# A change to a kernel

A Trainium2 kernel in Tile for eight cores. Each change is traced through the code before it is run; then its result is given, and at the end why.

## The inputs

From the reference program:

~~~python
D_MODEL = 2048
BATCH = 1
SEQ = 256
DEPTH = 1
CTX_LEN = 256
GRID_W = 64
GLA_HEADS = 4
GLA_V_WIDTH = D_MODEL // 2
GLA_K_WIDTH = GLA_V_WIDTH // 2
GLA_HEAD_K = GLA_K_WIDTH // GLA_HEADS
GLA_HEAD_V = GLA_V_WIDTH // GLA_HEADS
GLA_GATE_RANK = 16
GLA_GATE_TEMP = 16.0
GLA_CHUNK = 64
HY_WIDTH = D_MODEL // 2
HY_EMB_DIM = 33
HY_FILTER_HIDDEN = 64
HY_N_INNER = 2
HY_FAST_DECAY = 0.3
HY_SLOW_DECAY = 1.5
HY_DECAY_TARGET = 1e-2
FFN_HIDDEN = ((8 * D_MODEL // 3 + 255) // 256) * 256
NORM_EPS = 1e-6
IN_SIZES = (GLA_K_WIDTH, GLA_K_WIDTH, GLA_V_WIDTH, GLA_GATE_RANK, GLA_GATE_RANK,
            GLA_V_WIDTH, 3 * HY_WIDTH, 2 * D_MODEL)
IN_WIDTH = sum(IN_SIZES)
IN_OFFSETS = tuple(sum(IN_SIZES[:i + 1]) for i in range(len(IN_SIZES) - 1))
CTX_COL_START = IN_SIZES[0]
CTX_COL_END = sum(IN_SIZES[:5])
kernel_name = "hybrid_gla_hyena_dit_layer"
~~~

The reference program's inputs, by name, type and shape, before any split over the cores:

~~~text
x: bfloat16 [1, 256, 2048]
c: bfloat16 [1, 2048]
ctx: bfloat16 [1, 256, 2048]
c_ctx: bfloat16 [2048]
w_ada: bfloat16 [1, 2048, 12288]
b_ada: bfloat16 [1, 12288]
norm_pre_mix: bfloat16 [1, 2048]
norm_post_mix: bfloat16 [1, 2048]
norm_pre_ffn: bfloat16 [1, 2048]
norm_post_ffn: bfloat16 [1, 2048]
w_in: bfloat16 [1, 2048, 10272]
gla_wg_f: bfloat16 [1, 16, 512]
gla_bg_f: bfloat16 [1, 512]
gla_wg_b: bfloat16 [1, 16, 512]
gla_bg_b: bfloat16 [1, 512]
gla_norm: bfloat16 [1, 256]
hy_short_w: bfloat16 [1, 3, 3072]
hy_short_b: bfloat16 [1, 3072]
hy_emb_w: bfloat16 [1, 33, 64]
hy_emb_b: bfloat16 [1, 64]
hy_mlp_w: bfloat16 [1, 2, 64, 64]
hy_mlp_b: bfloat16 [1, 2, 64]
hy_freq: bfloat16 [1, 3, 64]
hy_out_w: bfloat16 [1, 64, 2048]
hy_skip: bfloat16 [1, 1024]
p_gla: bfloat16 [1, 1024, 2048]
p_hy: bfloat16 [1, 1024, 2048]
w_out: bfloat16 [1, 2048, 2048]
ffn_gate: bfloat16 [1, 2048, 5632]
ffn_up: bfloat16 [1, 2048, 5632]
ffn_down: bfloat16 [1, 5632, 2048]
~~~

## The kernel

This version passes the check below. Parts that the changes do not touch are left out, as marked.

~~~python
import math
import ml_dtypes
import numpy as np
from concourse import bass, mybir
AF = mybir.ActivationFunctionType
OP = mybir.AluOpType
BF = mybir.dt.bfloat16
F32 = mybir.dt.float32
EPS = 1e-6
RING = ("core_a", "core_b", "hbm")
def input_shard_spec():
    return {
        "p_gla": (None, None, RING),
        "p_hy": (None, None, RING),
        "w_out": (None, RING, None),
        "ffn_gate": (None, None, RING),
        "ffn_up": (None, None, RING),
        "ffn_down": (None, RING, None),
    }
CB_ID, CB_ONE, CB_C, CB_S, CB_ST = 0, 128, 256, 768, 1280
CB_MF, CB_MB, CB_3F, CB_3B, CB_LF, CB_LB = 1792, 2048, 2304, 2432, 2560, 2688
CB_N = 2816
# ... lines 23 to 37 left out
    same = (j // 64) == (i // 64)
# ... lines 39 to 53 left out
    cf = np.zeros((128, 16), np.float32)
# ... lines 55 to 57 left out
    cf[0, 2] = 0.0
# ... lines 59 to 63 left out
    cf[0, 8] = 1.0 / 512
    return cf
def const_z():
    L = 256
    t = np.linspace(0.0, 1.0, L, dtype=np.float32)[:, None]
    w = (2.0 * math.pi / L) * np.arange(L, dtype=np.float32)[:, None]
    fr = np.linspace(1e-4, 15, 16, dtype=np.float32)[None, :]
    z = np.concatenate([t, np.cos(fr * w), -np.sin(fr * w)], axis=-1)
    return np.ascontiguousarray(z.T.astype(np.float32))
def const_delta():
    return np.abs(np.linspace(math.log(0.3) / 1e-2, math.log(1.5) / 1e-2, 1024, dtype=np.float32)).reshape(1, 1024)
def kernel(tc, ins, outs):
    nc = tc.nc
    V, A, G, T, S = nc.vector, nc.scalar, nc.gpsimd, nc.tensor, nc.sync
# ... lines 78 to 88 left out
    ):
        def P(shape, dt=F32, name="pt"):
            return ps.tile(shape, dt, tag="pt", name=name)
        def W():
            return wp.tile([128, 16, 256], BF, tag="w8", name="w8")
        def Q(name):
            return qp.tile([128, 5632], BF, tag="q", name=name)
        def X(name):
            return xp.tile([128, 2048], BF, tag="x", name=name)
        def B1(shape, dt=BF, name="b1"):
            return b1p.tile(shape, dt, tag="b", name=name)
        def T2(shape, dt=F32, name="t2"):
            return t2p.tile(shape, dt, tag="t", name=name)
        queued = []
        def bulk(out, in_, depth=3, after=None):
            i = S.dma_start(out=out, in_=in_)
            if len(queued) >= depth:
                tc.add_manual_dep(i.ins, queued[-depth].ins.name,
                                  mybir.DependencyInfo(mybir.DependencyClass.Sync, mybir.DependencyReason.DATA),
                                  reason="few bulk loads in flight")
            queued.append(i)
            if after is not None:
                tc.add_manual_dep(i.ins, after.ins.name, mybir.DependencyInfo(mybir.DependencyClass.Sync, mybir.DependencyReason.DATA),
                                  reason="an exchange goes first")
        def wload(src, after=None):
            t = W()
            for k in (0, 8):
                bulk(t[:, k:k + 8, :], src[:, k:k + 8, :], after=after)
            return t
        r0 = sb.tile([128, 8, 8], F32, name="r0")
        r0b = sb.tile([128, 8, 8], F32, name="r0b")
        rx = sb.tile([128, 8, 512], BF, name="rx")
        rc = sb.tile([128, 8, 512], BF, name="rc")
        r1 = sb.tile([128, 8, 512], BF, name="r1")
        def halves(t):
            f = t[:].rearrange("p a b -> p (a b)")
            return [f[:, a * 2048:(a + 1) * 2048].rearrange("p (s n) -> p s n", s=8) for a in range(2)]
        r2, r3, r5 = halves(rc), halves(rx), halves(r1)
        r4 = r2
        with tc.collective(replica_groups=groups, sems=14, shared_outs=[r0[:], r0b[:], rx[:], rc[:], r1[:]]) as cc:
            sems = iter(cc.sems)
            def allgather(dst, src):
                k = next(sems)
                n = cc.remote_dma_broadcast_einops(dst, src, remote_sem=k, repeat="R p f -> S p R f")
                cc.wait_inc(k, n, acquire=[dst])
            def alltoall(dst, src):
                k = next(sems)
                n = cc.remote_dma_broadcast_einops(dst, src, remote_sem=k, rearrange="R p S f -> S p R f")
                cc.wait_inc(k, n, acquire=[dst])
            cst = sb.tile([32, 128], BF, name="cst")
            A.dma_start(out=cst[0:16, :], in_=ins["c"][0].rearrange("(r d) -> r d", d=128))
            A.dma_start(out=cst[16:32, :], in_=ins["c_ctx"][:].rearrange("(r d) -> r d", d=128))
            cbt = nc.inline_tensor(const_bf16(), name="cb_tab")
            cb = sb.tile([128, CB_N], BF, name="cb")
# ... lines 143 to 145 left out
            hyw = sb.tile([64, 64 * 3], BF, name="hyw")
            hyr = sb.tile([8, 64], BF, name="hyr")
            cf = sb.tile([128, 16], F32, name="cf")
            zt = sb.tile([33, 256], F32, name="zt")
# ... lines 150 to 162 left out
            wi = ins["w_in"][0].rearrange("(k p) n -> p k n", p=128)
            def load_ada(j, after=None):
                return wload(wa[:, :, bass.ds(spid * 256 + j * 2048, 256)], after)
            ada = {0: load_ada(0), 1: load_ada(1)}
            rows = lambda ap: ap.rearrange("(r d) -> r d", d=128)
            va = sb.tile([32, 128], BF, name="va")
            vst = sb.tile([128, 128], BF, name="vst")
            G.dma_start(out=va[16:28, :], in_=ins["b_ada"][0].rearrange("(j r d) -> j r d", j=6, d=128)[:, bass.ds(gpid * 2, 2), :])
            G.dma_start(out=va[0:16, :], in_=rows(ins["norm_pre_mix"][0]))
            wg = sb.tile([33, 256], BF, name="wg")
# ... lines 173 to 184 left out
            wlr = sb.tile([128, 16, 32], BF, name="wlr")
# ... lines 186 to 190 left out
            epst = sb.tile([128, 1], F32, name="epst")
# ... lines 192 to 195 left out
            cT = sb.tile([128, 16, 2], BF, name="cT")
# ... lines 197 to 199 left out
            rs = sb.tile([64, 4], F32, name="rs")
# ... lines 201 to 216 left out
            MAGIC = 12582912.0
            def mlp(i, hprev):
# ... lines 219 to 227 left out
                hnext = T2([64, 256]) if i < 2 else sb.tile([64, 256], BF, name="hd2")
# ... lines 229 to 234 left out
            vta = sb.tile([128, 28], F32, name="vta")
            V.tensor_copy(vta[:], pva[:])
            pm = P([128, 8])
            m0 = sb.tile([128, 8], F32, name="m0")
# ... lines 239 to 246 left out
            hywf = sb.tile([64, 192], F32, name="hywf")
# ... lines 248 to 251 left out
            hbf = sb.tile([64, 8], F32, name="hbf")
            V.tensor_copy(hbf[:, 0:6], pb[:, 0:6])
            def warm(n):
                pt = P([128, 512])
                for _ in range(n):
                    T.matmul(pt[:], lhsT=ident, rhs=ada[0][:, 0:2, :].rearrange("p a b -> p (a b)"), start=True, stop=True)
# ... lines 258 to 262 left out
            for n, off in ((0, sh * 128 + st * 5152 + st * sh * 128), (1, sh * 128 + 512 + st * 4768 + st * sh * 128)):
                for k in (0, 8):
                    bulk(w0[:, k:k + 8, n * 128:(n + 1) * 128], wi[:, k:k + 8, bass.ds(off, 128)])
            bulk(cb[:, 256:CB_MF], cbt[:, 256:CB_MF])
            w2 = wload(wi[:, :, bass.ds(sh * 256 + 2080 + st * 2048, 256)])
            wm = [wload(wi[:, :, bass.ds(spid * 256 + 6176 + i * 2048, 256)]) for i in range(2)]
            wpj = W()
            bulk(wpj[:, 0:8, :], ins["p_gla"][0].rearrange("(k p) n -> p k n", p=128))
            bulk(wpj[:, 8:16, :], ins["p_hy"][0].rearrange("(k p) n -> p k n", p=128))
            G.dma_start(out=cf[:], in_=nc.inline_tensor(const_f32(), name="cf_tab")[:, :])
            allgather(rc[:], sc[:].rearrange("p k t -> p (k t)"))
            outw = sb.tile([64, 512], BF, name="outw")
            G.dma_start(out=outw[:].rearrange("p (a n) -> p a n", a=2), in_=ins["hy_out_w"][0].rearrange("k (a n) -> k a n", a=2)[:, :, bass.ds(gh * 256, 256)])
            delta = sb.tile([128, 256], F32, name="delta")
            G.dma_start(out=delta[:], in_=nc.inline_tensor(const_delta(), name="delta_tab")[:, bass.ds(gh * 256, 256)].broadcast_to([128, 256]))
            hmt = np.zeros((8, 1), np.float32)
            hmt[4:] = 1.0
            hmask = sb.tile([128, 1], BF, name="hmask")
            G.dma_start(out=hmask[:], in_=nc.inline_tensor(hmt.astype(ml_dtypes.bfloat16), name="hm_tab")[bass.ds(gpid, 1), :].broadcast_to([128, 1]))
            r0v = r0[:].rearrange("p s (j k c) -> p j c s k", j=2, k=2)
            amod = sb.tile([128, 2, 16], F32, name="amod")
            smod = sb.tile([128, 2, 16], F32, name="smod")
            for c in range(2):
                V.scalar_tensor_tensor(amod[:, c, :].rearrange("p (s k) -> p s k", k=2), r0v[:, 1, c], 1.0,
                                       vta[:, 0:16].rearrange("p (s k) -> p s k", k=2), OP.add, OP.mult)
                V.tensor_copy(smod[:, c, :].rearrange("p (s k) -> p s k", k=2), r0v[:, 0, c])
            hc = Q("cxT")[:, 0:4096].rearrange("p (k t) -> p k t", k=16)
            hx = Q("xT")[:, 0:4096].rearrange("p (k t) -> p k t", k=16)
            ada[2] = load_ada(2)
            fw = [ins[k][0].rearrange("(k p) n -> p k n", p=128) for k in ("ffn_gate", "ffn_up")]
            def load_ffn(g, a):
                t = Q("wgu")[:].rearrange("p (k n) -> p k n", k=16)
                for k in (0, 8):
                    bulk(t[:, k:k + 8, :], fw[a][:, k:k + 8, g * 352:(g + 1) * 352])
                return t
            wgu = [[load_ffn(0, 0), load_ffn(0, 1)], None]
            def modulate(dst, src, c):
                v = src[:].rearrange("p s (k a t) -> p k a s t", k=16, a=2)
                for k in range(16):
                    o = dst[:, k, :].rearrange("p (a s t) -> p a s t", a=2, s=8)
                    if k % 3 == 1:
                        G.tensor_scalar(o, v[:, k], amod[:, c, k:k + 1], smod[:, c, k:k + 1], OP.mult, OP.add)
                    elif k % 3 == 2:
                        A.activation(o, v[:, k], AF.Identity, scale=amod[:, c, k:k + 1], bias=smod[:, c, k:k + 1])
                    else:
                        V.tensor_scalar(o, v[:, k], amod[:, c, k:k + 1], smod[:, c, k:k + 1], OP.mult, OP.add)
            modulate(hx, rx, 0)
            hprev = mlp(1, hprev)
            lr_tok = sb.tile([128, 4, 32], BF, name="lr_tok")
            def lr_z(first, h):
                pz = P([128, 64])
                for t in range(2):
                    for k in range(16):
                        T.matmul(pz[:, t * 32:t * 32 + 32], lhsT=h[:, k, t * 128:(t + 1) * 128], rhs=wlr[:, k, :], start=k == 0, stop=k == 15)
                V.tensor_copy(lr_tok[:, first:first + 2, :], pz[:].rearrange("p (t n) -> p t n", t=2))
            def gates_in(first, lrT):
                pl = P([32, 256], BF)
                for t in range(2):
                    T.transpose(pl[:, t * 128:(t + 1) * 128], lr_tok[:, first + t, :], ident)
                V.tensor_copy(lrT[0:32, :], pl[:])
            def gates_out(la, lrT):
                pg = P([128, 512])
                for t in range(2):
                    T.matmul(pg[:, t * 256:(t + 1) * 256], lhsT=lrT[:, t * 128:(t + 1) * 128], rhs=wg[:], start=True, stop=True)
                ab = T2([128, 512])
                A.activation(ab[:], pg[:], AF.Abs)
                A.activation(ab[:], ab[:], AF.Exp, scale=-1.0)
                A.activation(ab[:], ab[:], AF.Ln, bias=1.0)
                V.scalar_tensor_tensor(la[:].rearrange("p a b -> p (a b)"), pg[:], 0.0, ab[:], OP.min, OP.subtract)
            la_x = B1([128, 2, 256])
            la_c = B1([128, 2, 256])
            lrT_x = sb.tile([33, 256], BF, name="lrT_x")
            lrT_c = sb.tile([33, 256], BF, name="lrT_c")
            G.memset(lrT_x[:], 1.0)
            G.memset(lrT_c[:], 1.0)
            def ztile(w, c0, out):
                for k in range(16):
                    T.matmul(out, lhsT=w[:, k, c0:c0 + 128], rhs=hx[:, k, :], start=k == 0, stop=k == 15)
            def conv(dst, src, part, i):
                w = lambda tap: vt[:, 50 + tap * 6 + part * 2 + i:51 + tap * 6 + part * 2 + i]
                A.activation(dst, src, AF.Identity, scale=w(1), bias=vt[:, 68 + 2 * part + i:69 + 2 * part + i])
                d3 = dst.rearrange("p (r t) -> p r t", t=64)
                s3 = src.rearrange("p (r t) -> p r t", t=64)
                V.scalar_tensor_tensor(d3[:, :, 1:64], s3[:, :, 0:63], w(0), d3[:, :, 1:64], OP.mult, OP.add)
                V.scalar_tensor_tensor(d3[:, :, 0:63], s3[:, :, 1:64], w(2), d3[:, :, 0:63], OP.mult, OP.add)
            def sigmoid(dst, src, shape):
                tmp = T2([128] + shape[1:])[0:shape[0]]
                A.activation(tmp, src, AF.Abs)
                A.activation(tmp, tmp, AF.Exp, scale=-1.0)
                A.activation(tmp, tmp, AF.Ln, bias=1.0)
                V.scalar_tensor_tensor(tmp, src, 0.0, tmp, OP.min, OP.subtract)
                A.activation(dst, tmp, AF.Exp)
            v_tok = sb.tile([128, 2, 256], BF, name="v_tok")
            v_c = B1([128, 2, 256])
            k_c = sb.tile([128, 2, 128], BF, name="k_c")
            def v_z(h, dst, t):
                pz = P([128, 256])
                for k in range(16):
                    T.matmul(pz[:], lhsT=h[:, k, t * 128:(t + 1) * 128], rhs=w1[:, k, :], start=k == 0, stop=k == 15)
                A.copy(dst[:, t, :], pz[:])
            def k_z(t):
                pz = P([128, 128])
                for k in range(16):
                    T.matmul(pz[:], lhsT=hc[:, k, t * 128:(t + 1) * 128], rhs=w0[:, k, 128:256], start=k == 0, stop=k == 15)
                A.copy(k_c[:, t, :], pz[:])
            qs = sb.tile([128, 256], BF, name="qs")
            kb = sb.tile([128, 256], BF, name="kb")
            def pool_conv(part, src):
                c = X("pc")[:].bitcast(F32).rearrange("p (a i t) -> p a i t", a=2, i=2)
                A.copy(c[:, 1], src)
# ... lines 373 to 382 left out
            sT = sb.tile([128, 4, 128], BF, name="sT")
            G.memset(sT[:], 0.0)
            def merge(a):
                tk = slice(a * 128, (a + 1) * 128)
                gate = []
                for i in (1, 0):
                    pg = P([128, 2, 128])
                    for q in range(2):
                        for k in range(16):
                            T.matmul(pg[:, q, :], lhsT=wm[i][:, k, q * 128:(q + 1) * 128], rhs=hx[:, k, tk], start=k == 0, stop=k == 15)
                    yield None
                    t = sb.tile([128, 2, 128], BF, name=f"gate{a}{i}")
                    sigmoid(t[:], pg[:], [128, 2, 128])
                    gate.insert(0, t)
                    yield gate
            v_z(hx, v_tok, 0)
            lr_z(0, hx)
            modulate(hc, rc, 1)
            gates_in(0, lrT_x)
            hprev = mlp(2, hprev)
            A.preload_act_table_set("natural_log_exp_and_others")
            v_z(hx, v_tok, 1)
            gates_out(la_x, lrT_x)
            pv = P([128, 128], BF)
            T.transpose(pv[:, 0:76], vst[0:76, :], ident[0:76, 0:76])
            vt = sb.tile([128, 76], F32, name="vt")
            V.tensor_copy(vt[:], pv[:, 0:76])
            pxm = P([128, 16, 32], BF)
            for k in range(16):
                T.transpose(pxm[:, k, :], xm[0:32, k * 128:(k + 1) * 128], ident[0:32, 0:32])
            x2 = sb.tile([128, 16, 32], F32, name="x2")
            V.tensor_copy(x2[:], pxm[:])
            lr_z(2, hc)
            px = P([128, 2, 256], BF)
            for i in range(2):
                for t in range(2):
                    T.transpose(px[:, i, t * 128:(t + 1) * 128], v_tok[:, t, i * 128:(i + 1) * 128], ident)
            cv0 = pool_conv(0, px[:])
            pz0 = P([128, 2, 256])
            ztile(w0, 0, pz0[:, 0, :])
            gates_in(2, lrT_c)
            A.mul(qs[:], pz0[:, 0, :], 128.0 ** -0.5)
            ztile(w0, 128, pz0[:, 1, :])
            A.copy(kb[:], pz0[:, 1, :])
            cv2 = T2([128, 2, 256])
            for i in range(2):
                conv(cv2[:, i, :], pz0[:, i, :], 2, i)
            gates_out(la_c, lrT_c)
            pk = P([128, 2, 128], BF)
            for t in range(2):
                T.transpose(pk[:, t, :], kb[:, t * 128:(t + 1) * 128], ident)
            eq = [B1([128, 256]) for d in range(2)]
            ek = [B1([128, 256]) for d in range(2)]
            eb = [sb.tile([128, 256], BF, name=f"eb{d}") for d in range(2)]
            for d in range(2):
# ... lines 438 to 452 left out
            kst = sb.tile([128, 4, 128], BF, name="kst")
# ... lines 454 to 456 left out
            for d in range(2):
                for lst, a, b, nm in ((qd, qs, eq, "qd"), (kd, kb, ek, "kd"), (qb, qs, eb, "qb")):
                    t = sb.tile([128, 256], BF, name=f"{nm}{d}") if nm == "qb" else B1([128, 256])
# ... lines 460 to 466 left out
            for i in range(2):
# ... lines 468 to 473 left out
                G.tensor_tensor(hs[:, i, :], hbs[:], hfs[:], OP.add)
                G.tensor_tensor(hd[:, i, :], hbs[:], hfs[:], OP.subtract)
            pw = P([128, 4, 128])
            for d in range(2):
                tri = cb[:, (CB_LF, CB_LB)[d]:(CB_LF, CB_LB)[d] + 128]
                far = 0 if d == 0 else 1
                for t in range(2):
                    o = pw[:, d * 2 + t, :]
                    lac = lambda tt: la_c[:, tt, d * 128:(d + 1) * 128]
                    T.matmul(o, lhsT=tri, rhs=lac(t), start=True, stop=t != far)
                    if t == far:
                        T.matmul(o, lhsT=ones, rhs=lac(1 - t), start=False, stop=True)
            ew = B1([128, 4, 128])
            A.activation(ew[:], pw[:], AF.Exp, scale=1.0 / 16)
            ztile(w2, 128, pz2[:, 1, :])
            psc = P([128, 4, 128])
            for d in range(2):
                for t in range(2):
                    T.matmul(psc[:, d * 2 + t, :], lhsT=kd[d][:, t * 128:(t + 1) * 128], rhs=qd[d][:, t * 128:(t + 1) * 128], start=True, stop=True)
            for d in range(2):
                m = cb[:, (CB_MF, CB_MB)[d] + 128:(CB_MF, CB_MB)[d] + 256]
                for t in range(2):
                    V.copy_predicated(sT[:, 2 * d + t, :], m.bitcast(mybir.dt.uint16), psc[:, 2 * d + t, :])
            k_z(0)
            k_z(1)
            cv1 = T2([128, 2, 256])
            for i in range(2):
                conv(cv1[:, i, :], pz2[:, i, :], 1, i)
            u = B1([128, 2, 256])
            V.tensor_tensor(u[:], cv1[:], cv2[:], OP.mult)
            kw = B1([128, 4, 128])
            for d in range(2):
                V.tensor_tensor(kw[:, 2 * d:2 * d + 2, :], k_c[:], ew[:, 2 * d:2 * d + 2, :], OP.mult)
            v_z(hc, v_c, 0)
            v_z(hc, v_c, 1)
            sg = T2([128, 2, 256])
            sigmoid(sg[:], pz2[:], [128, 2, 256])
            ps0 = P([128, 2, 256])
            for d in range(2):
                for t in range(2):
                    T.matmul(ps0[:, d, :], lhsT=kw[:, 2 * d + t, :], rhs=v_c[:, t, :], start=t == 0, stop=t == 1)
            pu = P([128, 2, 256], BF)
            for t in range(2):
                for i in range(2):
                    T.transpose(pu[:, t, i * 128:(i + 1) * 128], u[:, i, t * 128:(t + 1) * 128], ident)
            uT = B1([128, 2, 256])
            A.copy(uT[:], pu[:])
            state = [[None] * 4, [None] * 4]
            order = [[0, 1, 2, 3], [3, 2, 1, 0]]
            for d in range(2):
                t = sb.tile([128, 256], BF, name=f"st{d}0")
                V.tensor_copy(t[:], ps0[:, d, :])
                state[d][order[d][0]] = t
            for n in range(3):
                for d in range(2):
                    c, nx = order[d][n], order[d][n + 1]
                    r = (c % 2) * 64
                    if d == 0:
                        pkv2 = P([128, 2, 256])
                    pkv = pkv2[:, d, :]
                    T.matmul(pkv, lhsT=kst[r:r + 64, 2 * d + c // 2, :], rhs=v_tok[r:r + 64, c // 2, :], start=True, stop=True)
                    last = c * 64 + (63 if d == 0 else 0)
                    t = sb.tile([128, 256], BF, name=f"st{d}{n + 1}")
                    V.scalar_tensor_tensor(t[:], state[d][c][:], eb[d][:, last:last + 1], pkv, OP.mult, OP.add)
                    state[d][nx] = t
            fa = sb.tile([128, 2, 256], BF, name="fa")
            fb = sb.tile([128, 2, 256], BF, name="fb")
            fc = sb.tile([128, 256], BF, name="fc")
            for f in range(2):
                pf = P([128, 2, 256])
                for i in range(2):
                    T.matmul(pf[:, 0, :], lhsT=Ct[:, i, f * 128:(f + 1) * 128], rhs=hs[:, i, :], start=i == 0, stop=i == 1)
                for i in range(2):
                    T.matmul(pf[:, 1, :], lhsT=Sp[:, i, f * 128:(f + 1) * 128], rhs=hd[:, i, :], start=i == 0, stop=i == 1)
                A.mul(fa[:, f, :], pf[:, 0, :], cf[:, 4 + f:5 + f])
                A.mul(fb[:, f, :], pf[:, 1, :], cf[:, 6 + f:7 + f])
                if f == 0:
                    A.mul(fc[:], pf[:, 0, :], cf[:, 6:7])
            pf = P([128, 256])
            for i in range(2):
                T.matmul(pf[:], lhsT=Sp[:, i, 0:128], rhs=hs[:, i, :], start=i == 0, stop=i == 1)
            V.scalar_tensor_tensor(fc[:], pf[:], cf[:, 8:9], fc[:], OP.mult, OP.add)
            ur = B1([128, 2, 256])
            vi = B1([128, 2, 256])
            for dst, tab in ((ur, Ct), (vi, Sp)):
                pf = P([128, 2, 256])
                for f in range(2):
                    for i in range(2):
                        T.matmul(pf[:, f, :], lhsT=tab[:, i, f * 128:(f + 1) * 128], rhs=uT[:, i, :], start=i == 0, stop=i == 1)
                A.copy(dst[:], pf[:])
            for dv in range(2):
                V.scalar_tensor_tensor(sg[:, dv, :], pz2[:, dv, :], vt[:, 48 + dv:49 + dv], sg[:, dv, :], OP.mult, OP.mult)
            po = P([128, 2, 256])
            for dv in range(2):
                for t in range(2):
                    o = po[:, dv, t * 128:(t + 1) * 128]
                    vv = v_tok[:, t, dv * 128:(dv + 1) * 128]
                    T.matmul(o, lhsT=vv, rhs=sT[:, t, :], start=True, stop=False)
                    T.matmul(o, lhsT=vv, rhs=sT[:, 2 + t, :], start=False, stop=False)
                    for c in (2 * t, 2 * t + 1):
                        for d in range(2):
                            T.matmul(po[:, dv, c * 64:(c + 1) * 64], lhsT=state[d][c][:, dv * 128:(dv + 1) * 128], rhs=qb[d][:, c * 64:(c + 1) * 64],
                                     start=False, stop=(c == 2 * t + 1 and d == 1))
            y4 = X("y4")[:].rearrange("p (a f t) -> p a f t", a=4, f=2)
            V.tensor_tensor(y4[:, 0], ur[:], fa[:], OP.mult)
            V.tensor_tensor(y4[:, 1], vi[:], fb[:], OP.mult)
            V.tensor_tensor(y4[:, 0], y4[:, 0], y4[:, 1], OP.add)
            V.tensor_tensor(y4[:, 2, 0], vi[:, 0], fc[:], OP.mult)
            V.tensor_tensor(y4[:, 2, 1], vi[:, 1], fa[:, 1], OP.mult)
            V.tensor_tensor(y4[:, 3], ur[:], fb[:], OP.mult)
            V.tensor_tensor(y4[:, 2], y4[:, 2], y4[:, 3], OP.subtract)
            ma = merge(0)
            next(ma)
            osq = B1([128, 2, 256])
            A.activation(osq[:], po[:], AF.Square)
            V.tensor_tensor(sg[:], sg[:], po[:], OP.mult)
            pn = P([128, 256])
            for dv in range(2):
                T.matmul(pn[:], lhsT=ones, rhs=osq[:, dv, :], start=dv == 0, stop=dv == 1)
            py = P([128, 2, 256])
            for i in range(2):
                for n, (src, tab) in enumerate(((0, Ct), (2, St))):
                    for f in range(2):
                        T.matmul(py[:, i, :], lhsT=y4[:, src, f, i * 128:(i + 1) * 128], rhs=tab[:, f, :], start=n == 0 and f == 0, stop=n == 1 and f == 1)
            rn = B1([128, 256], F32)
            A.activation(rn[:], pn[:], AF.Ln, scale=1.0 / 256, bias=epst[:])
            A.activation(rn[:], rn[:], AF.Exp, scale=-0.5)
            s1 = sb.tile([128, 2, 256], BF, name="s1")
            V.tensor_tensor(s1[:], sg[:], rn[:].unsqueeze(1).broadcast_to([128, 2, 256]), OP.mult)
            gate_a = next(ma)
            next(ma)
            yh = B1([128, 2, 256])
            yt = T2([128, 2, 256])
            for i in range(2):
                V.scalar_tensor_tensor(yt[:, i, :], u[:, i, :], vt[:, 74 + i:75 + i], py[:, i, :], OP.mult, OP.add)
            V.tensor_tensor(yh[:], yt[:], cv0, OP.mult)
            s1_sent = V.copy_predicated(s1[:].rearrange("p a b -> p (a b)"), hmask[:].bitcast(mybir.dt.uint16).broadcast_to([128, 512]), yh[:].rearrange("p a b -> p (a b)"))
            allgather(r1[:], s1[:].rearrange("p a b -> p (a b)"))
            for j in range(3, 5):
                ada[j] = load_ada(j)
            wo = W()
            wov = wo[:].rearrange("p a b -> p (a b)").rearrange("p (k n) -> p k n", k=2)
            wos = ins["w_out"][0].rearrange("(k p) n -> p k n", p=128)
            for k in range(2):
                bulk(wov[:, k, :], wos[:, k, :])
            g1 = load_ffn(1, 0)
            ada[5] = load_ada(5, s1_sent)
            wgu[1] = [g1, load_ffn(1, 1)]
            kn = (128, 128, 96, 128, 128, 96)
            ko = (0, 128, 256, 352, 480, 608)
            m1 = sb.tile([128, 8], F32, name="m1")
            md = sb.tile([128, 4, 16], F32, name="md")
            mdv = lambda a: md[:, a, :].rearrange("p (s k) -> p s k", k=2)
            vv2 = lambda a: vt[:, a:a + 16].rearrange("p (s k) -> p s k", k=2)
            rbv = r0b[:].rearrange("p s (j k) -> p j s k", j=4)
            def mod2(js):
                pm2 = P([128, 8])
                lo, hi = (js[0] - 2) * 2, (js[-1] - 1) * 2
                for j in js:
                    for h in range(2):
                        c0 = (j - 2) * 2 + h
                        for k in range(16):
                            T.matmul(pm2[:, c0:c0 + 1], lhsT=ada[j][:, k, h * 128:(h + 1) * 128], rhs=cT[:, k, 0:1], start=k == 0, stop=k == 15)
                V.tensor_tensor(m1[:, lo:hi], pm2[:, lo:hi], vta[:, 20 + lo:20 + hi], OP.add)
                allgather(r0b[:, :, lo:hi], m1[:, lo:hi])
            r1v = r1[:].rearrange("p s (a t) -> p s a t", a=2)
            def project(a, gate):
                tk = slice(a * 128, (a + 1) * 128)
                for i in (1, 0):
                    pa = P([128, 2, 128])
                    for q in range(2):
                        for k in range(8):
                            T.matmul(pa[:, q, :], lhsT=wpj[:, 8 * i + k, q * 128:(q + 1) * 128], rhs=r1v[:, 4 * i + k // 2, k % 2, tk], start=k == 0, stop=k == 7)
                    V.tensor_tensor(gate[i][:], gate[i][:], pa[:], OP.mult)
                    if i == 1:
                        yield None
                mg = B1([128, 2, 128])
                V.tensor_tensor(mg[:], gate[0][:], gate[1][:], OP.add)
                yield mg
            def reduce_out(rhs, lhs, nk, dst, between=None):
                snd = snp.tile([128, 8, 16, 16], BF, tag="snd", name="snd")
                for c in range(0, 16, 4):
                    pt = P([128, 4, 128])
                    for i in range(4):
                        for k in range(nk):
                            T.matmul(pt[:, i, :], lhsT=lhs(k, c + i), rhs=rhs(k), start=k == 0, stop=k == nk - 1)
                    o = snd[:, :, c:c + 4, :].rearrange("p s c t -> p c s t")
                    i_ = pt[:].rearrange("p c (s t) -> p c s t", s=8)
                    if c % 8 == 0:
                        V.tensor_copy(o, i_)
                    else:
                        A.copy(o, i_)
                    if between:
                        between(c)
                alltoall(dst, snd[:].rearrange("p s c t -> p s (c t)"))
            def reduce_in(r):
                pt = P([128, 256])
                for s in range(8):
                    T.matmul(pt[:], lhsT=ident, rhs=r[:, s, :], start=s == 0, stop=s == 7)
                return pt[:].rearrange("p (c t) -> p c t", c=16)
            def square(src):
                sq = B1([128, 16, 16])
                A.activation(sq[:], src, AF.Square)
                return sq
            def rstd(sq):
                pt = P([128, 16])
                for k in range(16):
                    T.matmul(pt[:], lhsT=ones, rhs=sq[:, k, :], start=k == 0, stop=k == 15)
                r = T2([128, 16])
                A.activation(r[:], pt[:], AF.Ln, scale=1.0 / 2048, bias=epst[:])
                A.activation(r[:], r[:], AF.Exp, scale=-0.5)
                return r[:].unsqueeze(1).broadcast_to([128, 16, 16])
            bc = lambda a: md[:, a, :].unsqueeze(2).broadcast_to([128, 16, 16])
            h2_sent = []
            def mid(a):
                xa = x2[:, :, a * 16:(a + 1) * 16]
                py = reduce_in(r2[a])
                sq = square(py)
                yield
                ra = rstd(sq)
                t1 = T2([128, 16, 16])
                V.tensor_tensor(t1[:], py, bc(0), OP.mult)
                V.tensor_tensor(t1[:], t1[:], ra, OP.mult)
                V.tensor_tensor(xa, xa, t1[:], OP.add)
                sq = square(xa)
                yield
                rb = rstd(sq)
                t2 = T2([128, 16, 16])
                V.tensor_tensor(t2[:], xa, bc(2), OP.mult)
                V.tensor_tensor(t2[:], t2[:], rb, OP.mult)
                h2 = B1([128, 16, 16])
                h2_sent.append(V.tensor_tensor(h2[:], t2[:], bc(1), OP.add))
                allgather(r3[a], h2[:].rearrange("p c t -> p (c t)"))
            act = [[sb.tile([128, 3, 128], BF, name=f"act{a}{g}") for g in range(2)] for a in range(2)]
            def gate_up(a, gm):
                g, m = gm // 3, gm % 3
                r3v = r3[a].rearrange("p s (c t) -> p c s t", c=16)
                n = 128 if m < 2 else 96
                pt = P([128, 2, 128])
                for i in range(2):
                    for k in range(16):
                        T.matmul(pt[0:n, i, :], lhsT=wgu[g][i][:, k, m * 128:m * 128 + n], rhs=r3v[:, k], start=k == 0, stop=k == 15)
                return pt, n, a, g, m
            def gate_up_post(pt, n, a, g, m):
                sil = T2([128, 128])
                sigmoid(sil[0:n, :], pt[0:n, 0, :], [n, 128])
                V.tensor_tensor(sil[0:n, :], sil[0:n, :], pt[0:n, 0, :], OP.mult)
                V.tensor_tensor(act[a][g][0:n, m, :], sil[0:n, :], pt[0:n, 1, :], OP.mult)
            def down(a, between=None):
                reduce_out(lambda k: act[a][k // 3][0:kn[k], k % 3, :], lambda k, c: wd[k // 2][0:kn[k], k % 2, c * 128:(c + 1) * 128], 6, r4[a], between)
            def last(a):
                xa = x2[:, :, a * 16:(a + 1) * 16]
                py = reduce_in(r4[a])
                sq = square(py)
                yield
                ra = rstd(sq)
                t1 = T2([128, 16, 16])
                V.tensor_tensor(t1[:], py, bc(3), OP.mult)
                V.tensor_tensor(t1[:], t1[:], ra, OP.mult)
                ob = B1([128, 2, 128])
                V.tensor_tensor(ob[:].rearrange("p g (t c) -> p c g t", c=8), xa.rearrange("p (c g) t -> p c g t", g=2),
                                t1[:].rearrange("p (c g) t -> p c g t", g=2), OP.add)
                yield
                po = P([128, 2, 128], BF)
                for g in range(2):
                    T.transpose(po[:, g, :], ob[:, g, :], ident)
                so = B1([128, 2, 128])
                V.tensor_copy(so[:], po[:])
                allgather(r5[a], so[:].rearrange("p g d -> p (g d)"))
            def store(a):
                ov = outs[0][0, a * 128:(a + 1) * 128, :].rearrange("(s t) (c n) -> (t c) s n", s=8, c=8)
                (S, A)[a].dma_start(out=ov, in_=r5[a])
            gate_a = next(ma)
            mod2((2, 3, 4))
            V.tensor_tensor(mdv(0), rbv[:, 0], vv2(0), OP.mult)
            V.tensor_copy(mdv(1), rbv[:, 1])
            V.scalar_tensor_tensor(mdv(2), rbv[:, 2], 1.0, vv2(16), OP.add, OP.mult)
            def out_proj(a, m, between=None):
                reduce_out(lambda k: m[:, k, :], lambda k, c: wov[:, k, c * 128:(c + 1) * 128], 2, r2[a], between)
            mb = merge(1)
            for gate_b in mb:
                pass
            for mg in project(0, gate_a):
                pass
            out_proj(0, mg)
            for mg in project(1, gate_b):
                pass
            m0 = mid(0)
            out_proj(1, mg, lambda c: next(m0, None) if c >= 4 else None)
            next(m0, None)
            mod2((5,))
            V.tensor_tensor(mdv(3), rbv[:, 3], vv2(32), OP.mult)
            m1_ = mid(1)
            for n in range(12):
                st_ = gate_up(n // 6, n % 6)
                if n in (1, 2, 3):
                    next(m1_, None)
                if n:
                    gate_up_post(*prev)
                prev = st_
                if n == 3:
                    wd = []
                    for k in range(0, 6, 2):
                        t = W()[:].rearrange("p a b -> p (a b)").rearrange("p (k n) -> p k n", k=2)
                        for i in range(2):
                            n = kn[k + i]
                            bulk(t[0:n, i, :], ins["ffn_down"][0, ko[k + i]:ko[k + i] + n, :], after=h2_sent[1])
                        wd.append(t)
            gate_up_post(*prev)
            down(0)
            l0, l1 = last(0), last(1)
            down(1, lambda c: next(l0, None))
            for _ in l0:
                pass
# ... lines 788 to 792 left out
~~~

## The check

Each version is built for the chip and then run in the instruction-level simulator with its race detector on. The run must end, and the outputs must be finite and agree with the reference within bounds. A version can fail by a data race, a semaphore race, a deadlock, NaN or inf, wrong values, a read of memory that it has not written, or a refusal by the build. The simulator fills memory that was never written with NaN and refuses most reads of bytes that still belong to an earlier tile. Tile gives a tile its slot at its first write; tiles of one tag take their slots in the order in which the code first writes them, while other ready work may be reordered; a deadlock over slots is found when the kernel is built. The race detector takes semaphore waits and drains, with what follows from them, as order. Queue order serves between TensorE's matmuls and transposes, except in the row-tile case below; on another engine it does not order a compute instruction's write after an earlier compute instruction's read, whatever the distance. It also counts as data races, when nothing orders them, two engines on one PSUM bank and 32-partition quadrant, reads included; two matmuls from different row tiles of one tiling mode into one bank and quadrant; and two Pool instructions in which different Q7 cores both read or both write the same 16 partitions, the cores being counted from each operand's start partition. A wait on an engine's compute instruction covers its earlier compute instructions. Most reads of SBUF or PSUM bytes last written under another tensor's name are refused, padding included.

## Change 1, to the kernel above

~~~diff
--- before.py
+++ after.py
@@ -288,14 +288,14 @@
                 V.tensor_copy(smod[:, c, :].rearrange("p (s k) -> p s k", k=2), r0v[:, 0, c])
             hc = Q("cxT")[:, 0:4096].rearrange("p (k t) -> p k t", k=16)
             hx = Q("xT")[:, 0:4096].rearrange("p (k t) -> p k t", k=16)
-            ada[2] = load_ada(2)
             fw = [ins[k][0].rearrange("(k p) n -> p k n", p=128) for k in ("ffn_gate", "ffn_up")]
-            def load_ffn(g, a):
+            def load_ffn(g, a, after=None):
                 t = Q("wgu")[:].rearrange("p (k n) -> p k n", k=16)
                 for k in (0, 8):
-                    bulk(t[:, k:k + 8, :], fw[a][:, k:k + 8, g * 352:(g + 1) * 352])
+                    bulk(t[:, k:k + 8, :], fw[a][:, k:k + 8, g * 352:(g + 1) * 352], after=after)
                 return t
-            wgu = [[load_ffn(0, 0), load_ffn(0, 1)], None]
+            ada[2] = load_ada(2)
+            wgu = [[load_ffn(0, 0)], None]
             def modulate(dst, src, c):
                 v = src[:].rearrange("p s (k a t) -> p k a s t", k=16, a=2)
                 for k in range(16):
@@ -410,6 +410,9 @@
             pxm = P([128, 16, 32], BF)
             for k in range(16):
                 T.transpose(pxm[:, k, :], xm[0:32, k * 128:(k + 1) * 128], ident[0:32, 0:32])
+            dsk = sb.tile([128, 2, 128], BF, name="dsk")
+            for i in range(2):
+                A.mul(dsk[:, i, :], ident, vt[:, 74 + i:75 + i])
             x2 = sb.tile([128, 16, 32], F32, name="x2")
             V.tensor_copy(x2[:], pxm[:])
             lr_z(2, hc)
@@ -497,49 +500,29 @@
             k_z(0)
             k_z(1)
             cv1 = T2([128, 2, 256])
-            for i in range(2):
-                conv(cv1[:, i, :], pz2[:, i, :], 1, i)
+            sg = T2([128, 2, 256])
+            conv(cv1[:, 0, :], pz2[:, 0, :], 1, 0)
+            A.activation(sg[:], pz2[:], AF.Abs)
+            conv(cv1[:, 1, :], pz2[:, 1, :], 1, 1)
+            A.activation(sg[:], sg[:], AF.Exp, scale=-1.0)
             u = B1([128, 2, 256])
             V.tensor_tensor(u[:], cv1[:], cv2[:], OP.mult)
             kw = B1([128, 4, 128])
             for d in range(2):
                 V.tensor_tensor(kw[:, 2 * d:2 * d + 2, :], k_c[:], ew[:, 2 * d:2 * d + 2, :], OP.mult)
             v_z(hc, v_c, 0)
+            neg = T2([128, 2, 256])
+            A.activation(neg[:], pz2[:], AF.Relu, scale=-1.0)
+            A.activation(sg[:], sg[:], AF.Ln, bias=1.0)
+            G.tensor_tensor(sg[:], sg[:], neg[:], OP.add)
             v_z(hc, v_c, 1)
-            sg = T2([128, 2, 256])
-            sigmoid(sg[:], pz2[:], [128, 2, 256])
-            ps0 = P([128, 2, 256])
-            for d in range(2):
-                for t in range(2):
-                    T.matmul(ps0[:, d, :], lhsT=kw[:, 2 * d + t, :], rhs=v_c[:, t, :], start=t == 0, stop=t == 1)
-            pu = P([128, 2, 256], BF)
-            for t in range(2):
-                for i in range(2):
-                    T.transpose(pu[:, t, i * 128:(i + 1) * 128], u[:, i, t * 128:(t + 1) * 128], ident)
-            uT = B1([128, 2, 256])
-            A.copy(uT[:], pu[:])
-            state = [[None] * 4, [None] * 4]
-            order = [[0, 1, 2, 3], [3, 2, 1, 0]]
-            for d in range(2):
-                t = sb.tile([128, 256], BF, name=f"st{d}0")
-                V.tensor_copy(t[:], ps0[:, d, :])
-                state[d][order[d][0]] = t
-            for n in range(3):
-                for d in range(2):
-                    c, nx = order[d][n], order[d][n + 1]
-                    r = (c % 2) * 64
-                    if d == 0:
-                        pkv2 = P([128, 2, 256])
-                    pkv = pkv2[:, d, :]
-                    T.matmul(pkv, lhsT=kst[r:r + 64, 2 * d + c // 2, :], rhs=v_tok[r:r + 64, c // 2, :], start=True, stop=True)
-                    last = c * 64 + (63 if d == 0 else 0)
-                    t = sb.tile([128, 256], BF, name=f"st{d}{n + 1}")
-                    V.scalar_tensor_tensor(t[:], state[d][c][:], eb[d][:, last:last + 1], pkv, OP.mult, OP.add)
-                    state[d][nx] = t
+            gz = B1([128, 2, 256])
+            for dv in range(2):
+                A.mul(gz[:, dv, :], pz2[:, dv, :], vt[:, 48 + dv:49 + dv])
             fa = sb.tile([128, 2, 256], BF, name="fa")
             fb = sb.tile([128, 2, 256], BF, name="fb")
             fc = sb.tile([128, 256], BF, name="fc")
-            for f in range(2):
+            def filter_dft(f):
                 pf = P([128, 2, 256])
                 for i in range(2):
                     T.matmul(pf[:, 0, :], lhsT=Ct[:, i, f * 128:(f + 1) * 128], rhs=hs[:, i, :], start=i == 0, stop=i == 1)
@@ -549,20 +532,71 @@
                 A.mul(fb[:, f, :], pf[:, 1, :], cf[:, 6 + f:7 + f])
                 if f == 0:
                     A.mul(fc[:], pf[:, 0, :], cf[:, 6:7])
-            pf = P([128, 256])
-            for i in range(2):
-                T.matmul(pf[:], lhsT=Sp[:, i, 0:128], rhs=hs[:, i, :], start=i == 0, stop=i == 1)
-            V.scalar_tensor_tensor(fc[:], pf[:], cf[:, 8:9], fc[:], OP.mult, OP.add)
+            for j in range(3, 5):
+                ada[j] = load_ada(j)
+            wo = W()
+            wov = wo[:].rearrange("p a b -> p (a b)").rearrange("p (k n) -> p k n", k=2)
+            wos = ins["w_out"][0].rearrange("(k p) n -> p k n", p=128)
+            for k in range(2):
+                bulk(wov[:, k, :], wos[:, k, :])
+            wgu[0].append(load_ffn(0, 1))
+            filter_dft(0)
+            pu = P([128, 2, 256], BF)
+            for t in range(2):
+                for i in range(2):
+                    T.transpose(pu[:, t, i * 128:(i + 1) * 128], u[:, i, t * 128:(t + 1) * 128], ident)
+            uT = B1([128, 2, 256])
+            A.copy(uT[:], pu[:])
+            ps0 = P([128, 2, 256])
+            for d in range(2):
+                for t in range(2):
+                    T.matmul(ps0[:, d, :], lhsT=kw[:, 2 * d + t, :], rhs=v_c[:, t, :], start=t == 0, stop=t == 1)
+            state = [[None] * 4, [None] * 4]
+            order = [[0, 1, 2, 3], [3, 2, 1, 0]]
+            for d in range(2):
+                t = sb.tile([128, 256], BF, name=f"st{d}0")
+                A.copy(t[:], ps0[:, d, :])
+                state[d][order[d][0]] = t
+            def step(n):
+                pkv = P([128, 2, 256])
+                for d in range(2):
+                    c = order[d][n]
+                    r = (c % 2) * 64
+                    T.matmul(pkv[:, d, :], lhsT=kst[r:r + 64, 2 * d + c // 2, :], rhs=v_tok[r:r + 64, c // 2, :], start=True, stop=True)
+                for d in range(2):
+                    c, nx = order[d][n], order[d][n + 1]
+                    last = c * 64 + (63 if d == 0 else 0)
+                    t = sb.tile([128, 256], BF, name=f"st{d}{n + 1}")
+                    V.scalar_tensor_tensor(t[:], state[d][c][:], eb[d][:, last:last + 1], pkv[:, d, :], OP.mult, OP.add)
+                    state[d][nx] = t
             ur = B1([128, 2, 256])
             vi = B1([128, 2, 256])
-            for dst, tab in ((ur, Ct), (vi, Sp)):
+            def u_dft(dst, tab):
                 pf = P([128, 2, 256])
                 for f in range(2):
                     for i in range(2):
                         T.matmul(pf[:, f, :], lhsT=tab[:, i, f * 128:(f + 1) * 128], rhs=uT[:, i, :], start=i == 0, stop=i == 1)
                 A.copy(dst[:], pf[:])
-            for dv in range(2):
-                V.scalar_tensor_tensor(sg[:, dv, :], pz2[:, dv, :], vt[:, 48 + dv:49 + dv], sg[:, dv, :], OP.mult, OP.mult)
+            step(0)
+            filter_dft(1)
+            step(1)
+            u_dft(ur, Ct)
+            u_dft(vi, Sp)
+            pf = P([128, 256])
+            for i in range(2):
+                T.matmul(pf[:], lhsT=Sp[:, i, 0:128], rhs=hs[:, i, :], start=i == 0, stop=i == 1)
+            V.scalar_tensor_tensor(fc[:], pf[:], cf[:, 8:9], fc[:], OP.mult, OP.add)
+            step(2)
+            A.activation(sg[:], sg[:], AF.Exp, scale=-1.0)
+            G.tensor_tensor(sg[:], sg[:], gz[:], OP.mult)
+            y4 = X("y4")[:].rearrange("p (a f t) -> p a f t", a=4, f=2)
+            V.tensor_tensor(y4[:, 0], ur[:], fa[:], OP.mult)
+            V.tensor_tensor(y4[:, 3], ur[:], fb[:], OP.mult)
+            V.tensor_tensor(y4[:, 1], vi[:], fb[:], OP.mult)
+            V.tensor_tensor(y4[:, 0], y4[:, 0], y4[:, 1], OP.add)
+            V.tensor_tensor(y4[:, 2, 0], vi[:, 0], fc[:], OP.mult)
+            V.tensor_tensor(y4[:, 2, 1], vi[:, 1], fa[:, 1], OP.mult)
+            V.tensor_tensor(y4[:, 2], y4[:, 2], y4[:, 3], OP.subtract)
             po = P([128, 2, 256])
             for dv in range(2):
                 for t in range(2):
@@ -574,51 +608,31 @@
                         for d in range(2):
                             T.matmul(po[:, dv, c * 64:(c + 1) * 64], lhsT=state[d][c][:, dv * 128:(dv + 1) * 128], rhs=qb[d][:, c * 64:(c + 1) * 64],
                                      start=False, stop=(c == 2 * t + 1 and d == 1))
-            y4 = X("y4")[:].rearrange("p (a f t) -> p a f t", a=4, f=2)
-            V.tensor_tensor(y4[:, 0], ur[:], fa[:], OP.mult)
-            V.tensor_tensor(y4[:, 1], vi[:], fb[:], OP.mult)
-            V.tensor_tensor(y4[:, 0], y4[:, 0], y4[:, 1], OP.add)
-            V.tensor_tensor(y4[:, 2, 0], vi[:, 0], fc[:], OP.mult)
-            V.tensor_tensor(y4[:, 2, 1], vi[:, 1], fa[:, 1], OP.mult)
-            V.tensor_tensor(y4[:, 3], ur[:], fb[:], OP.mult)
-            V.tensor_tensor(y4[:, 2], y4[:, 2], y4[:, 3], OP.subtract)
-            ma = merge(0)
-            next(ma)
             osq = B1([128, 2, 256])
             A.activation(osq[:], po[:], AF.Square)
             V.tensor_tensor(sg[:], sg[:], po[:], OP.mult)
-            pn = P([128, 256])
-            for dv in range(2):
-                T.matmul(pn[:], lhsT=ones, rhs=osq[:, dv, :], start=dv == 0, stop=dv == 1)
             py = P([128, 2, 256])
+            for n, (src, tab) in enumerate(((0, Ct), (2, St))):
+                if n == 1:
+                    pn = P([128, 256])
+                    for dv in range(2):
+                        T.matmul(pn[:], lhsT=ones, rhs=osq[:, dv, :], start=dv == 0, stop=dv == 1)
+                for i in range(2):
+                    for f in range(2):
+                        T.matmul(py[:, i, :], lhsT=y4[:, src, f, i * 128:(i + 1) * 128], rhs=tab[:, f, :], start=n == 0 and f == 0 and i == 0, stop=False,
+                                 skip_group_check=True)
             for i in range(2):
-                for n, (src, tab) in enumerate(((0, Ct), (2, St))):
-                    for f in range(2):
-                        T.matmul(py[:, i, :], lhsT=y4[:, src, f, i * 128:(i + 1) * 128], rhs=tab[:, f, :], start=n == 0 and f == 0, stop=n == 1 and f == 1)
+                T.matmul(py[:, i, :], lhsT=dsk[:, i, :], rhs=u[:, i, :], start=False, stop=i == 1, skip_group_check=True)
             rn = B1([128, 256], F32)
             A.activation(rn[:], pn[:], AF.Ln, scale=1.0 / 256, bias=epst[:])
             A.activation(rn[:], rn[:], AF.Exp, scale=-0.5)
+            yh = B1([128, 2, 256])
             s1 = sb.tile([128, 2, 256], BF, name="s1")
             V.tensor_tensor(s1[:], sg[:], rn[:].unsqueeze(1).broadcast_to([128, 2, 256]), OP.mult)
-            gate_a = next(ma)
-            next(ma)
-            yh = B1([128, 2, 256])
-            yt = T2([128, 2, 256])
-            for i in range(2):
-                V.scalar_tensor_tensor(yt[:, i, :], u[:, i, :], vt[:, 74 + i:75 + i], py[:, i, :], OP.mult, OP.add)
-            V.tensor_tensor(yh[:], yt[:], cv0, OP.mult)
+            V.tensor_tensor(yh[:], py[:], cv0, OP.mult)
             s1_sent = V.copy_predicated(s1[:].rearrange("p a b -> p (a b)"), hmask[:].bitcast(mybir.dt.uint16).broadcast_to([128, 512]), yh[:].rearrange("p a b -> p (a b)"))
             allgather(r1[:], s1[:].rearrange("p a b -> p (a b)"))
-            for j in range(3, 5):
-                ada[j] = load_ada(j)
-            wo = W()
-            wov = wo[:].rearrange("p a b -> p (a b)").rearrange("p (k n) -> p k n", k=2)
-            wos = ins["w_out"][0].rearrange("(k p) n -> p k n", p=128)
-            for k in range(2):
-                bulk(wov[:, k, :], wos[:, k, :])
-            g1 = load_ffn(1, 0)
-            ada[5] = load_ada(5, s1_sent)
-            wgu[1] = [g1, load_ffn(1, 1)]
+            g1 = load_ffn(1, 0, s1_sent)
             kn = (128, 128, 96, 128, 128, 96)
             ko = (0, 128, 256, 352, 480, 608)
             m1 = sb.tile([128, 8], F32, name="m1")
@@ -662,10 +676,11 @@
                     if c % 8 == 0:
                         V.tensor_copy(o, i_)
                     else:
-                        A.copy(o, i_)
+                        sent = A.copy(o, i_)
                     if between:
                         between(c)
                 alltoall(dst, snd[:].rearrange("p s c t -> p s (c t)"))
+                return sent
             def reduce_in(r):
                 pt = P([128, 256])
                 for s in range(8):
@@ -743,23 +758,31 @@
             def store(a):
                 ov = outs[0][0, a * 128:(a + 1) * 128, :].rearrange("(s t) (c n) -> (t c) s n", s=8, c=8)
                 (S, A)[a].dma_start(out=ov, in_=r5[a])
+            ma, mb = merge(0), merge(1)
+            next(ma)
+            next(ma)
+            mod2((2, 3, 4))
+            next(ma)
             gate_a = next(ma)
-            mod2((2, 3, 4))
             V.tensor_tensor(mdv(0), rbv[:, 0], vv2(0), OP.mult)
             V.tensor_copy(mdv(1), rbv[:, 1])
             V.scalar_tensor_tensor(mdv(2), rbv[:, 2], 1.0, vv2(16), OP.add, OP.mult)
             def out_proj(a, m, between=None):
-                reduce_out(lambda k: m[:, k, :], lambda k, c: wov[:, k, c * 128:(c + 1) * 128], 2, r2[a], between)
-            mb = merge(1)
-            for gate_b in mb:
-                pass
-            for mg in project(0, gate_a):
-                pass
-            out_proj(0, mg)
-            for mg in project(1, gate_b):
-                pass
+                return reduce_out(lambda k: m[:, k, :], lambda k, c: wov[:, k, c * 128:(c + 1) * 128], 2, r2[a], between)
+            next(mb)
+            next(mb)
+            next(mb)
+            gate_b = next(mb)
+            p0, p1 = project(0, gate_a), project(1, gate_b)
+            next(p0)
+            mg0 = next(p0)
+            next(p1)
+            sent = out_proj(0, mg0)
+            ada[5] = load_ada(5, sent)
+            mg1 = next(p1)
             m0 = mid(0)
-            out_proj(1, mg, lambda c: next(m0, None) if c >= 4 else None)
+            sent = out_proj(1, mg1, lambda c: next(m0, None) if c >= 4 else None)
+            wgu[1] = [g1, load_ffn(1, 1, sent)]
             next(m0, None)
             mod2((5,))
             V.tensor_tensor(mdv(3), rbv[:, 3], vv2(32), OP.mult)
~~~

### Trace

1. Hunks in order.
 - Loads: `load_ffn` gains `after`; `load_ffn(0, 1)` moves out of the first `wgu` (tag q, S queue).
 - `dsk` [128,2,128] bf16 is new and is written by ScalarE from `ident` and `vt`.
 - The conv/gate region: `sg` and `neg` (tag t), `gz` (tag b), two Pool adds/multiplies. The state update becomes `step(n)` with one `pkv` bank. The filter DFT becomes `filter_dft(f)`. `ada[3]`, `ada[4]`, `wo` and `wgu[0][1]` are loaded here.
 - `y4` moves ahead of `po`, and `merge(0)` leaves this place.
 - `py` becomes one bank with one start, plus two `dsk` matmuls; `yt` goes.
 - `g1` waits on `s1_sent`; `reduce_out` returns `sent`.
 - The tail: merge, `mod2` and project are reordered; `ada[5]` and `wgu[1][1]` wait on `sent`.

2. Tag q. First writes before: wgu00, wgu01, xT, cxT, g1, wgu11. After: wgu00, xT, cxT, wgu01, g1, wgu11. In the passing version the two weights were live when xT and cxT were written, and nothing frees the weights before `gate_up`, so the pool has at least four slots. Now wgu01 takes the fourth. g1 takes the slot of cxT, whose last reader is `v_z(hc, v_c, 1)`, and wgu11 takes that of xT, whose last readers are in `merge(1)`, before `out_proj(1)`. No cycle.

3. Tag w8. The order is still ada2, ada3, ada4, wo, ada5, then three `wd`. The slots they need are freed by ada0, w0, w1, w2, the merge weights or `mod2`, none of which needs a later bulk load. The bulk chain (`queued[-depth]`) now has ada5 after `out_proj(0)`, which needs only `wo`, an earlier load, and wgu11 after `out_proj(1)`. `mod2((5,))` comes after both. The slot count is in the left-out lines, but no wait points backwards in the order. `sent` is an `A.copy` at c = 12, so the name is bound before the return.

4. Gate arithmetic. `sg` = |z|, then exp(-|z|), then ln(1+·). `neg` = relu(-z). Their sum is ln(1+exp(-|z|)) - min(z,0), and `Exp` with scale -1 gives the sigmoid. Multiplying by `gz` = z·vt gives what the old `scalar_tensor_tensor` gave. Pool operands `sg`, `neg` and `gz` are all SBUF tiles, so the rule that GpSimd has no PSUM access is kept. The Trainium skill (ScalarE: Activation LUTs) puts relu into every table set, so `AF.Relu` needs no other set.

5. `pz2` is read by ScalarE (`Abs`, `Relu`, `A.mul`) while `conv` has VectorE read it (`s3`). Can these reads meet in one bank? Two engines in one bank within one tensor are serialised by Tile, reads included, so these get waits.

6. Tags t and b. Before, the tag t order from cv1 on was cv1, tmp, sg; now it is cv1, sg, neg. If `sg` must wait for a slot, `ab` is freed by its last read, which stands before `sg` in the code. `gz` adds one to tag b; it is released by the Pool multiply, which needs only `sg`. `u` now lives until the `dsk` matmuls; before, it lived until `yt`, after the same `py`. No cycle appears.

7. `py`: 2·256·4 = 2048 bytes, one bank. The only start is at n=0, i=0, f=0: it clears the bits of the whole bank and writes columns 0–255. i=0, f=1 adds. i=1, f=0 without start finds clear bits in columns 256–511 and overwrites; f=1 adds. The n=1 matmuls add, and then `dsk[:, i, :]`, a diagonal of vt[74+i], adds D·u. All have K=128, so there is one row tile and queue order serves. Values agree with the old `yt` up to rounding. `yh` reads one PSUM operand, `py`.

8. State update. Old lines: for each d, `T.matmul(pkv, ...)` and then at once `V.scalar_tensor_tensor(t[:], ..., pkv, ...)`. The d=1 matmul wrote the same `pkv2` bank that VectorE had just read for d=0. That cross-engine pair got a wait: matmul d=0 → VectorE d=0 → matmul d=1.
 New lines: a first loop issues both matmuls, and a second loop has the two VectorE reads. The wait between the matmuls goes away with the interleaving.

9. Does that matter for two TensorE writes? By hand, `order` = [[0,1,2,3],[3,2,1,0]] and `r = (c % 2) * 64`:
 - step(0): d=0 c=0 r=0; d=1 c=3 r=64.
 - step(1): d=0 c=1 r=64; d=1 c=2 r=0.
 - step(2): d=0 c=2 r=0; d=1 c=1 r=64.
 Each matmul takes `kst[r:r + 64, ...]` and `v_tok[r:r + 64, ...]`, so K=64, and the row tile starts at 0 for one and at 64 for the other: same tiling mode, different row tiles, in every step.

10. Destination: `pkv[:, d, :]` of `P([128, 2, 256])` in F32. d=0 is bytes 0–1023 and d=1 is bytes 1024–2047 of one 2 KiB bank, on all 128 partitions, so all four quadrants are shared. Disjoint columns do not help: the Trainium skill (PSUM — Partial Sum Buffer) says that different row tiles cannot access one bank at the same time, that software must synchronise them, and that such writes raise the collision error or give wrong sums.

11. Could something else order the pair? Tile gives two TensorE instructions queue order only, and that does not serve across row tiles. `kst` and `v_tok` were written well before; neither operand of the second matmul comes from the first matmul. The first reader of the bank, VectorE for d=0, stands after both matmuls in the code, so no completion of the first is awaited before the second. The `pkv` slot wait precedes both. The pair is open.

12. Are there other row-tile pairs? `act` and `wd` use 96 rows in `down`, unchanged. The left-out lines have no bearing on this pair.

13. Tail. `merge` yields four times; four `next(ma)` calls and four `next(mb)` calls give full gates, index 0 inserted last. `next(p0)`, `mg0 = next(p0)`, `next(p1)`, `mg1 = next(p1)` match the two yields of `project`. The sequence of exchanges taking `next(sems)` stays r1, r0b, r2[0], r3[0], r2[1], so semaphores keep their use.

14. Weighing: every other place closes. The pair in `step` is unordered for all three n on any schedule, in a bank shared by row tiles 0 and 64, and `step(0)` is met first. The values may well come out right in simulation, but the race detector counts this pair. Forecast: a data race at the two `pkv` matmuls of `step(0)`.

Verdict before the run: it fails with a data race (chance of passing: 4 in 100).

### Result

The version failed with a data race.

~~~text
concourse.bass_interp.WorkerRaceCondition: Worker process crashed during simulation: 1 (exit code 1), 2 (exit code 1), 3 (exit code 1), 4 (exit code 1), 5 (exit code 1), 6 (exit code 1), 7 (exit code 1), 8 (exit code 1)
Worker 1 raised bass_rust.PsumBankConflict: PSUM bank conflict (core 0): PE WRITE(pt_900) and the earlier PE WRITE(pt_900) both use PSUM bank 0, partitions 0-31, and nothing orders them: the earlier instruction is PE instruction #761 and engine PE is only synchronized with PE instructions through #735. PSUM collision: two Tensor Engine matmuls from different row tiles (stationary operands at SBUF partitions 0 and 64, tiling mode 64x128) write the same PSUM bank quadrant (partitions 0-127 and 0-127) without ordering. The PE array runs different row tiles of one tiling mode concurrently; on trn2 [cut]
Prior Instruction I-901 :  PE Matmult out=[dt.float32@pt_900_set:[[512, 128], [1, 256]]] in=[dt.bfloat16@v_tok_398_set:[[512, 64], [1, 256]], dt.bfloat16@kst_695_set:[[512, 64], [1, 128]]] start_tensor_calc=True stop_tensor_calc=True tile_size=(64, 128) tile_position=(0, 0) ldweights=False  layer=timed_kernel
Current Instruction I-902 :  PE Matmult out=[dt.float32@pt_900_set+256:[[512, 128], [1, 256]]] in=[dt.bfloat16@v_tok_398_set+33024:[[512, 64], [1, 256]], dt.bfloat16@kst_695_set+33152:[[512, 64], [1, 128]]] start_tensor_calc=True stop_tensor_calc=True tile_size=(64, 128) tile_position=(64, 0) ldweights=False  update:S[PE_88]+=2 layer=timed_kernel
Prior Instruction Traceback:
File "kernel.py", line 580, in kernel
step(0)
File "kernel.py", line 565, in step
T.matmul(pkv[:, d, :], lhsT=kst[r:r + 64, 2 * d + c // 2, :], rhs=v_tok[r:r + 64, c // 2, :], start=True, stop=True)
~~~

## Trying a fix

Steps 8 to 11 found it: I-901 and I-902 are the d=0 and d=1 matmuls of `step(0)`, row tiles 0 and 64, both writing `pt_900` in bank 0. PE #761 is the earlier; PE is synchronised only through #735. Separate banks cure every step and keep both matmuls ahead of the reads.

~~~diff
--- before.py
+++ after.py
@@ -559,14 +559,14 @@
                 state[d][order[d][0]] = t
             def step(n):
-                pkv = P([128, 2, 256])
+                pkv = [P([128, 256]) for d in range(2)]
                 for d in range(2):
                     c = order[d][n]
                     r = (c % 2) * 64
-                    T.matmul(pkv[:, d, :], lhsT=kst[r:r + 64, 2 * d + c // 2, :], rhs=v_tok[r:r + 64, c // 2, :], start=True, stop=True)
+                    T.matmul(pkv[d][:], lhsT=kst[r:r + 64, 2 * d + c // 2, :], rhs=v_tok[r:r + 64, c // 2, :], start=True, stop=True)
                 for d in range(2):
                     c, nx = order[d][n], order[d][n + 1]
                     last = c * 64 + (63 if d == 0 else 0)
                     t = sb.tile([128, 256], BF, name=f"st{d}{n + 1}")
-                    V.scalar_tensor_tensor(t[:], state[d][c][:], eb[d][:, last:last + 1], pkv[:, d, :], OP.mult, OP.add)
+                    V.scalar_tensor_tensor(t[:], state[d][c][:], eb[d][:, last:last + 1], pkv[d][:], OP.mult, OP.add)
                     state[d][nx] = t
             ur = B1([128, 2, 256])
~~~

Two live tiles never share a bank, so the row tiles now write different banks, and a reused slot waits for its VectorE reader. Each step takes two PSUM slots instead of one; both are freed by reads that need only `state` and `eb`, so a slot deadlock is unlikely. The build had already passed. The main risk is a later fault that the early stop hid, such as in the reordered tail. Chance of passing: 88 in 100.

The patched version passed the check.

The run confirms that separate banks close the race and that nothing behind it fails this check; the patched version was not run on a chip. It cures the fault and keeps both matmuls ahead of the reads, at the price of a second PSUM slot in each step. The forecast's "reads that need only `state` and `eb`" is too narrow: they also need `pkv`, hence `kst` and `v_tok`.

## Why change 1 failed

The deciding rule, in the message and in the Trainium skill (PSUM — Partial Sum Buffer), is that different row tiles of one tiling mode may not write one bank and quadrant unordered. Before the change, the d=1 matmul waited for the d=0 VectorE read of its bank, and that read for the first matmul. On trn2 such writes raise the collision error at 4 or more fp32 columns per matmul, and these write 256, so the fault is one of the chip too; this kernel was not run on one.

The trace in hindsight. The forecast was right, and steps 8 to 11 decided it.

Step 2 shows at least four q slots and then gives `g1` and wgu11 theirs as if there were exactly four; with more slots less would have to wait, so its conclusion stands. Step 3 is too narrow where it says that `out_proj(0)` "needs only `wo`": its `mg0` also rests on `wpj` and `wm`. Those are earlier loads too, so its conclusion stands.

Step 3 rested on left-out lines for the w8 slot count. The patched version passed with the same loads, tags and `py` group, which settles in simulation the doubts of steps 2 to 7 and 13.

To carry over. When a loop that alternates a K=64 matmul with a read of its result is split into all matmuls, then all reads, check whether the matmuls start at different SBUF row offsets and write one PSUM bank and quadrant: the read between them may have been their only ordering.
